# A change to a kernel

A Trainium2 kernel in raw Bass. Each change is traced through the code before it is run; then its result is given, and at the end why.

## The inputs

From the reference program:

~~~python
D_MODEL = 1024
BATCH = 1
SEQ = 1024
DEPTH = 1
HEAD_DIM = 64
ATTN_HEADS_PER_GROUP = 8
DILATED_GROUPS = ((128, 1), (512, 4), (2048, 16))
N_GROUPS = 3
ATTN_WIDTH = ATTN_HEADS_PER_GROUP * HEAD_DIM
N_ATTN_HEADS = N_GROUPS * ATTN_HEADS_PER_GROUP
QBLOCK = 128
N_BUCKETS = 32
MAX_DISTANCE = 2048
RWKV_HEADS = 8
RWKV_HEAD_SIZE = 64
RWKV_WIDTH = RWKV_HEADS * RWKV_HEAD_SIZE
DECAY_LORA = 64
AAA_LORA = 64
GN_EPS = 64e-5
RMS_EPS = 1e-6
QKV_COLS = 3 * N_GROUPS * ATTN_WIDTH
OFF_ATTN_GATE = QKV_COLS
OFF_RWKV = OFF_ATTN_GATE + ATTN_WIDTH
RWKV_SHIFT_COLS = 3 * RWKV_WIDTH + DECAY_LORA + AAA_LORA
OFF_RWKV_GATE = OFF_RWKV + RWKV_SHIFT_COLS
OFF_MERGE = OFF_RWKV_GATE + RWKV_WIDTH
IN_COLS = OFF_MERGE + 2 * D_MODEL
DEPTH_2 = 2
N_A_LAYERS = DEPTH_2 // 2
N_B_LAYERS = DEPTH_2 - N_A_LAYERS
CHUNK = 128
A_WIDTH = 2 * D_MODEL
A_GROUPS = 8
A_GROUP_CH = A_WIDTH // A_GROUPS
N_Q_HEADS = D_MODEL // HEAD_DIM
N_KV_HEADS = 4
Q_PER_KV = N_Q_HEADS // N_KV_HEADS
def setup_inputs(seed=0):
    out = dict(first_inputs(seed))
    for name, value in second_inputs(seed + 1).items():
        if name != "x":
            out[name + "_2"] = value
    return out
def setup_inputs(seed=0):
    import zlib
    import numpy as np
    out = dict(_drawn_inputs(seed))
    spreads = {}
    factors = {'rwkv_ln_b': 5.25, 'a_ln_g_2': 2.926, 'a_ln_b_2': 6.997}
    for name, (base, spread) in spreads.items():
        noise = np.random.default_rng([zlib.crc32(name.encode()), seed]).standard_normal(out[name].shape)
        drawn = base * np.exp(spread * noise) if base else spread * noise
        out[name] = __import__('jax').numpy.asarray(drawn.astype(out[name].dtype))
    for name, factor in factors.items():
        out[name] = (out[name] * factor).astype(out[name].dtype)
    return out
~~~

## The kernel

This version passes the check below. Parts that the changes do not touch are left out, as marked.

~~~python
from contextlib import ExitStack
import math
import numpy as np
import concourse.bass as bass
from concourse import mybir
F32 = mybir.dt.float32
F32R = mybir.dt.float32r
ALU = mybir.AluOpType
ACT = mybir.ActivationFunctionType
P = 128
T = 1024
D = 1024
HALF = 512
KT = D // P
PAIRS = 4
GROUPS = 3
DILATION = (1, 4, 16)
ATTN = 512
C = 64
NCH = T // C
LINE = 384
OFF_Q, OFF_K, OFF_V = 0, 1536, 3072
OFF_ZA, OFF_R, OFF_RK, OFF_RV, OFF_LORA, OFF_ZR = 4608, 5120, 5632, 6144, 6656, 6784
OFF_GA, OFF_GR = 7296, 8320
AW = 2048
QP = 8
FAR = 1e30
EPS = 1e-6
GN_EPS = 64e-5
KB = 1024
# ... lines 31 to 61 left out
NCONST = 128 * 4 + 64 * 2 + 64 * 6 + 64 + 128 + 256
class Own:
    def __init__(self, eng, chain):
        self.eng, self.chain, self.count = eng, chain, {}
    def __call__(self, ins, signal=None):
        s, n = signal if isinstance(signal, tuple) else (signal, None)
        s = self.chain if s is None else s
        ins.then_inc(s, 1)
        n = self.count.get(s.name, 0) + 1 if n is None else n
        self.count[s.name] = n
        self.eng.wait_ge(s, n)
def build(nc, d, out, stop=99):
    ctx = ExitStack()
    with ctx:
        base = (nc.sbuf_base + 255) // 256 * 256
        def at(name, kb, shape, dt=F32):
            n = int(np.prod(shape[1:])) * 4
            assert kb * KB + n <= 207 * KB + 512, (name, kb, n)
            return nc.alloc_sbuf_tensor_at(name, list(shape), dt, offset=base + int(kb * KB))
        def sem(name):
            return ctx.enter_context(nc.semaphore(name))
        G = [nc.alloc_psum_tensor(f"gemm{h}", [P, HALF], F32) for h in range(2)]
        S2 = nc.alloc_psum_tensor("scores", [P, 2 * HALF], F32)
        PT2 = nc.alloc_psum_tensor("probs_t", [P, 2 * HALF], F32)
        PV = nc.alloc_psum_tensor("weighted", [P, HALF], F32)
        MB = nc.alloc_psum_tensor("max_rows", [P, HALF], F32)
# ... lines 88 to 97 left out
        mask_a = cst[:, 512:640]
# ... lines 99 to 137 left out
        upw = at("lora_up", 205.5, [P, 512])
        oF = at("o_f32", 96, [P, 8, T])
        lora = at("lora", 96, [P, T])
        rT, bon, rkT = at("r_t", 100, [P, T]), at("bonus", 104, [P, T]), at("rk_t", 108, [P, T])
        AM = at("a_mats", 128, [P, 2, NCH, 3, C])
        BK = at("b_k", 152, [P, NCH, 2, C])
# ... lines 144 to 152 left out
        SV = at("state_and_v", 172.5, [P, 2, 2, NCH, C])
# ... lines 154 to 156 left out
        Aab = at("a_ab", 200.5, [P, NCH, C])
# ... lines 158 to 201 left out
        lines_d = nc.dram_tensor("lines_scratch", (GROUPS, 8, P, LINE), F32).ap()
        oA_d = nc.dram_tensor("attn_out_scratch", (PAIRS, P, T), F32).ap()
        x2_d = nc.dram_tensor("x2_scratch", (P, KT, T), F32).ap()
        gates_d = nc.dram_tensor("gates_scratch", (P, 2 * KT, T), F32).ap()
        x3_d = nc.dram_tensor("x3_scratch", (P, KT, T), F32).ap()
        units = []
        def unit(name, w, rows, col, nk=KT):
            units.append((name, w[rows:rows + nk * P, col:col + P].rearrange("(k p) n -> p k n", p=P), nk))
        w_in = d["w_in"][0]
# ... lines 211 to 215 left out
        U_R = len(units)
# ... lines 217 to 220 left out
        U_SIDE = []
# ... lines 222 to 230 left out
        U_M = len(units)
# ... lines 232 to 235 left out
        U_O = len(units)
        for j in range(KT):
            unit("wo", d["w_out"][0], 0, j * P)
        U_V = len(units)
# ... lines 240 to 242 left out
        U_UZ = len(units)
# ... lines 244 to 246 left out
        U_AO = len(units)
# ... lines 248 to 250 left out
        U_KV = len(units)
# ... lines 252 to 254 left out
        U_QZ = len(units)
# ... lines 256 to 258 left out
        U_BO = len(units)
        for j in range(KT):
            unit("bo", d["b_w_out_2"][0], 0, j * P)
        U_END = len(units)
        outs_before, n = [], 0
        for u in range(U_END):
            outs_before.append(n)
            n += not (U_AO <= u < U_KV and (u - U_AO) % 2 == 0)
        last_unit = {0: 0, 1: U_R, 2: U_M, 3: U_V, 4: U_KV, 5: U_END}.get(stop, U_END)
        def side_plan(total):
            more = (total - 112) // 2
            counts = [("in", 8), ("norm", 4), ("bonus", 16 + more), *((f"amat{f}", 3) for f in range(4)), ("rows", 8 + more),
                      *((f"inv{i}", 2 if i % 2 else 1) for i in range(11)), *((f"scan{i}", 1) for i in range(48))]
            plan, n = {}, 0
            for place, k in counts:
                plan[place] = (n, n + k)
                n += k
            assert n == total
            return plan
        chunk_half = (range(NCH // 2), range(NCH // 2, NCH))
        SIDE = [side_plan(16 * (U_SIDE[p + 1] - U_SIDE[p])) for p in range(PAIRS)]
        quads = [(p, g, t) for p in range(PAIRS) for g in range(GROUPS) for t in range(4)]
        slot_of = {20 * p + 6 * g + 7 + t: c for c, (p, g, t) in enumerate(quads)}
        quad = [(i, i // 2, i % 2) for i in range(4)]
        pairwise = (quad[0], quad[2], quad[1], quad[3])
        v_slot = {20 * p + 6 * g + 7: 3 * p + g for p in range(PAIRS) for g in range(GROUPS)}
        A_SLOTS = 20 * PAIRS
        A_END = 20 * PAIRS + 5
        def key_blocks(g, n):
            first = n == 0 if g == 0 else (n % 2 == 0 if g == 1 else True)
            return (1,) if first else (0, 1)
        def runs(first):
            if first[0] == first[1]:
                return [(slice(0, 4), first[0])]
            return [(slice(i, 4, 2), b0) for i, b0 in enumerate(first)]
        def natural(ap, g, t):
            if g == 0:
                return ap[:, :, 256 * t:256 * t + 256]
            r = DILATION[g]
            return ap.rearrange("p x (l r) -> p x r l", r=r)[:, :, r // 4 * t:r // 4 * (t + 1), :]
        def permuted(ap, g):
            return ap if g == 0 else ap.rearrange("p x (r l) -> p x r l", r=DILATION[g] // 4)
        def perm_half(ap, g, h):
            if g == 0:
                return ap[:, HALF * h:HALF * h + HALF]
            r = DILATION[g]
            n = HALF // r
            return ap.rearrange("p (r l) -> p l r", r=r)[:, n * h:n * h + n, :]
        def nat_half(ap, g):
            return ap if g == 0 else ap.rearrange("p (l r) -> p l r", r=DILATION[g])
        made = {}
        def E(name):
            if name not in made:
                made[name] = sem(name)
            return made[name]
        PART = {"o": 0, "m": 8, "h2": 16, "y": 24, "xn": 40, "ys": 48}
# ... lines 315 to 320 left out
        def wait(eng, name, n):
            if n > 0:
                eng.wait_ge(E(name), n)
        def emptied(u, h):
            return g_evac[h], outs_before[u] + 1
        def wait_full(eng, u, h):
            eng.wait_ge(g_full[h], u + 1)
        @block.sync
        def _(sp):
            for i in range(8):
                sp.dma_start(xt[:, i, :], d["x"][0, i * P:(i + 1) * P, :]).then_inc(E(f"x_in{i // 4}"), 16)
            for u in range(last_unit):
                name, src, nk = units[u]
                if u >= 2:
                    sp.wait_ge(E("w_split"), u - 1)
                sp.dma_start(raw[:, u % 2, 0:nk, :], src).then_inc(w_raw[u % 2], 16)
                if u < U_R and u % 10 in (2, 5, 8):
                    p, g = u // 10, u % 10 // 3
# ... lines 339 to 360 left out
        def _(pool):
            Q = Own(pool, E("pool_chain"))
# ... lines 363 to 380 left out
        def _(pe):
            def gemm_step(u, h, k, hi, lo, start=True, stop_=True):
                nk, s = units[u][2], u % 2
                if k == 0:
# ... lines 385 to 392 left out
                if k == nk - 1:
                    m.then_inc(g_full[h], 1)
            def gemm_half(u, h, hi, lo, ready=None, start=True, stop_=True):
                for k in range(units[u][2]):
                    if ready:
                        ready(k, h)
                    gemm_step(u, h, k, hi, lo, start, stop_)
            def moving(hi, lo):
                return (lambda k, h: hi[:, k, HALF * h:HALF * h + HALF]), (lambda k, h: lo[:, k, HALF * h:HALF * h + HALF])
# ... lines 402 to 404 left out
            for g in range(GROUPS):
                wait(pe, "line_sb", g)
                pe.matmul(PV[0:8, 0:LINE], rb33[:, 8 * g:8 * g + 8], hot_sb[:, g, :], start=True, stop=True).then_inc(E("line_full"), 1)
            wait(pe, "c_in", 16)
            wait(pe, "prm_in", 16 * 17)
# ... lines 410 to 420 left out
            def v_rows(gi):
                u = 10 * (gi // 3) + 3 * (gi % 3) + 2
                for h in range(2):
                    pe.wait_ge(g_evac[h], outs_before[u] + 1)
                wait(pe, "pt_done", 4 * gi)
                for t in range(2):
                    for i in range(4):
                        m = pe.transpose(PT2[:, (4 * t + i) * P:(4 * t + i + 1) * P], vT[:, (4 * t + i) * P:(4 * t + i + 1) * P], ident)
                    m.then_inc(E("v_tr"), 1)
# ... lines 430 to 442 left out
            def transposes(c):
                p, g, t = quads[c]
                pe.wait_ge(E("exp_done"), c + 1)
                wait(pe, "pt_done", c)
                pe.wait_ge(E("v_rows"), 2 * (3 * p + g) + 2)
                for i, hh, ti in quad:
                    for b in key_blocks(g, 2 * t + ti):
                        m = pe.transpose(PT2[:, i * 256 + b * P:i * 256 + b * P + P], prob[:, i, b * P:b * P + P], ident)
                m.then_inc(E("pt_full"), 1)
            def to_rows(out, col):
                for i, hh, ti in pairwise:
                    m = pe.matmul(out[64 * hh:64 * hh + 64, ti * P:ti * P + P], col[:, i:i + 1].to_broadcast([P, 64]), ident, start=True, stop=True)
                return m
# ... lines 456 to 484 left out
            if stop == 1:
                return
            rows2 = (slice(0, 64), slice(64, 128))
            halves = (slice(0, HALF), slice(HALF, T))
            def side(p, place):
                for i in range(*SIDE[p][place]):
                    gemm_step(U_SIDE[p] + i // 16, i // 8 % 2, i % 8, *H1)
            def spread(dst, col, done):
                for n in range(8):
                    for hh, r in enumerate(rows2):
                        m = pe.matmul(dst[r, n * P:n * P + P], stat[:, col + 2 * n + hh:col + 2 * n + hh + 1].to_broadcast([P, C]), ident, start=True, stop=True)
                m.then_inc(E(done), 1)
            def head_sums(src, done):
                for n in range(8):
                    m = pe.matmul(PV[:, 2 * n:2 * n + 2], src[:, n * P:n * P + P], blocks[:, 0:P:C], start=True, stop=True)
                m.then_inc(E(done), 1)
            for u in range(U_R, U_R + 4):
                for h in range(2):
                    gemm_half(u, h, *H1)
            for p in range(PAIRS):
                wait(pe, "lora_tanh", 1)
                wait(pe, "up_in", 32)
                wait(pe, "y_centred", p)
                wait(pe, "y_sq", p)
                for h in range(2):
                    m = pe.matmul(PT2[:, halves[h]], upw[64:128, p * P:p * P + P], lora[64:128, halves[h]], start=True, stop=True)
                m.then_inc(E("a_full"), 1)
                wait(pe, "y_normed", p)
                for h in range(2):
                    m = pe.matmul(S2[:, halves[h]], upw[0:64, p * P:p * P + P], lora[0:64, halves[h]], start=True, stop=True)
                m.then_inc(E("lw_full"), 1)
                side(p, "in")
                wait(pe, "k_sq", p + 1)
                head_sums(ksq, "knorm_full")
                side(p, "norm")
                wait(pe, "lw_tanh", p + 1)
                wait(pe, "kinv", p + 1)
                spread(S2, 112, "kinv_full")
                wait(pe, "rkr", p + 1)
                wait(pe, "a_tanh", p + 1)
                for h in range(2):
                    m = pe.matmul(PT2[:, halves[h]], blocks, rkr[:, halves[h]], start=True, stop=True)
                m.then_inc(E("bonus_full"), 1)
                side(p, "bonus")
                wait(pe, "ak_ready", p + 1)
                wait(pe, "bonus_done", p + 1)
                for f in range(4):
                    hh, cq = f // 2, f % 2
                    if f >= 2:
                        wait(pe, "amat_done", 4 * p + f - 1)
                    for i in range(8):
                        c = 8 * cq + i
                        m = pe.matmul((S2, PT2)[cq][:, i * P:i * P + P], BK[rows2[hh], c, :, :], AM[rows2[hh], hh, c, 0:3:2, :], start=True, stop=True)
                    m.then_inc(E("amat_full"), 1)
                    side(p, f"amat{f}")
                for f in range(4):
                    wait(pe, "bk_rows", 4 * p + f - 1)
                    for i in range(4):
                        m = pe.transpose((PV, MB)[f % 2][:, i * P:i * P + P], BK[:, 4 * f + i, :, :], ident)
                    m.then_inc(E("bk_tr"), 1)
                for f in range(5):
                    wait(pe, "bk_rows", 4 * p + 3 + f % 2)
                    wait(pe, "vr_even", 4 * p + f - 1)
                    wait(pe, "vr_odd", 5 * p + f - 1)
                    for w in range(4 * f, min(4 * f + 4, 17)):
                        m = pe.transpose((PV, MB)[f % 2][:, (w % 4) * P:(w % 4) * P + P], vpad[:, C * w:C * w + P], ident)
                    m.then_inc(E("vr_tr"), 1)
                side(p, "rows")
                wait(pe, "a_level", 6 * p + 1)
                wait(pe, "amat_done", 4 * p + 4)
                for hf in range(2):
                    for c in chunk_half[hf]:
                        for r in rows2:
                            m = pe.matmul(PT2[r, c * C:c * C + C], AmT[r, 0, c, :], ident2[r, :], start=True, stop=True)
                    m.then_inc(E("inv_first"), 1)
                side(p, "inv0")
                for lv in range(1, 6):
                    wait(pe, "a_level", 6 * p + lv + 1)
                    for hf in range(2):
                        wait(pe, "inv_sb", 12 * p + 2 * lv - 1 + hf)
                        for c in chunk_half[hf]:
                            for r in rows2:
                                m = pe.matmul(S2[r, c * C:c * C + C], AmT[r, lv % 2, c, :], Tm[r, c, :], start=True, stop=True)
                        m.then_inc(E("invx_full"), 1)
                    side(p, f"inv{2 * lv - 1}")
                    for hf in range(2):
                        wait(pe, "invx_sb", 10 * p + 2 * lv - 1 + hf)
                        if lv < 5:
                            for c in chunk_half[hf]:
                                for r in rows2:
                                    pe.matmul(PT2[r, c * C:c * C + C], TT[r, c, :], Xs[r, c, :], start=True, stop=True)
                        for c in chunk_half[hf]:
                            for r in rows2:
                                m = pe.matmul(S2[r, c * C:c * C + C], Xs[r, c, :], TT[r, c, :], start=True, stop=True)
                        m.then_inc(E("inv_full"), 1)
                    side(p, f"inv{2 * lv}")
                wait(pe, "vr_even", 4 * p + 4)
                wait(pe, "vr_odd", 5 * p + 5)
                wait(pe, "inv_sb", 12 * p + 12)
                for c in range(NCH):
                    n = NCH * p + c
                    wait(pe, "state", n + 1)
                    for hh, r in enumerate(rows2):
                        m = pe.matmul(PV[r, 0:C], AM[:, hh, c, 0, :], SV[:, hh, 0, c, :], start=True, stop=True)
                    m.then_inc(E("sx_full"), 1)
                    side(p, f"scan{3 * c}")
                    wait(pe, "sx_sb", n + 1)
                    for hh, r in enumerate(rows2):
                        m = pe.matmul(MB[r, 0:C], TT[r, c, :], xs[r, :], start=True, stop=True)
                    m.then_inc(E("su_full"), 1)
                    side(p, f"scan{3 * c + 1}")
                    wait(pe, "su_even", n + 1)
                    wait(pe, "su_odd", n + 1)
                    if c < NCH - 1:
                        for hh, r in enumerate(rows2):
                            m = pe.matmul(PT2[r, 0:C], BKt[:, c, C * hh:C * hh + C], SV[:, hh, 1, c, :], start=True, stop=True)
                        m.then_inc(E("ss_full"), 1)
                    for hh, r in enumerate(rows2):
                        o = S2[r, c * C:c * C + C]
                        pe.matmul(o, SV[:, hh, 0, c, :], AM[:, hh, c, 2, :], start=True, stop=False)
                        m = pe.matmul(o, SV[:, hh, 1, c, :], AM[:, hh, c, 1, :], start=False, stop=True)
                    if c == NCH - 1:
                        m.then_inc(E("y_full"), 1)
                    side(p, f"scan{3 * c + 2}")
                wait(pe, "y_sb", p + 1)
                for h in range(2):
                    m = pe.matmul(PT2[:, halves[h]], centre, yT[:, halves[h]], start=True, stop=True)
                m.then_inc(E("centred_full"), 1)
                wait(pe, "y_sq", p + 1)
# ... lines 614 to 618 left out
            OA, OR = moving(ohi[:, 0:4, :], olo[:, 0:4, :]), moving(ohi[:, 4:8, :], olo[:, 4:8, :])
# ... lines 620 to 625 left out
            def sum_squares(k):
                sums[0] += 1
                wait(pe, "sq", sums[0])
                for i in range(8):
                    m = pe.matmul(PV[:, i:i + 1], sq_buf[k % 2][:, i * P:i * P + P], ones[:, 0:1], start=k == 0 and i == 0, stop=k == KT - 1 and i == 7)
                m.then_inc(E("sq_used"), 1)
            def spread_rstd():
                sums[1] += 1
                wait(pe, "rstd", sums[1])
                for i in range(8):
                    m = pe.matmul(S2[:, i * P:i * P + P], stat[:, 344 + i:345 + i].to_broadcast([P, P]), ident, start=True, stop=True)
                m.then_inc(E("rstd_full"), 1)
            MG = moving(mhi, mlo[:, :, 0, :])
# ... lines 639 to 662 left out
            def v_rows_of(i):
                for h in range(2):
                    pe.wait_ge(g_evac[h], outs_before[U_V + i] + 1)
                wait(pe, "vln_rows", 2 * i)
                for t in range(2):
                    for n in range(4):
                        m = pe.transpose(PT2[:, (4 * t + n) * P:(4 * t + n + 1) * P], vg[:, (4 * t + n) * P:(4 * t + n + 1) * P], ident)
                    m.then_inc(E("vg_tr"), 1)
# ... lines 671 to 700 left out
            def y_ready(k0):
                return lambda k, h: wait(pe, "low_part", PART["y"] + k0 + k + 1)
# ... lines 703 to 718 left out
            XN = moving(xnhi, xnlo)
# ... lines 720 to 729 left out
            def key_blocks2(n):
                return (1,) if n == 0 else (0, 1)
            def scores2(c):
                i, t = c // 4, c % 4
                for h in range(2):
                    pe.wait_ge(g_evac[h], outs_before[U_QZ + 2 * i] + 1)
                wait(pe, "ttr_done", len(quads) + c)
                for x, hh, ti in pairwise:
                    n = 2 * t + ti
                    b0 = key_blocks2(n)[0]
                    r = rows2[hh]
                    m = pe.matmul(S2[:, x * 256 + b0 * P:x * 256 + 256], q2[r, i % 2, n * P:n * P + P], kd[r, i // 2, (n - 1 + b0) * P:(n + 1) * P],
                                  start=True, stop=True)
                m.then_inc(E("s_full"), 1)
            def transposes2(c):
                t = c % 4
                wait(pe, "pn_done", c + 1)
                wait(pe, "pt_done", len(quads) + c)
                for x, hh, ti in quad:
                    for b in key_blocks2(2 * t + ti):
                        m = pe.transpose(PT2[:, x * 256 + b * P:x * 256 + b * P + P], pr2[:, c % 2, x, b * P:b * P + P], ident)
                m.then_inc(E("pt_full"), 1)
            def weighted2(c):
                i, t = c // 4, c % 4
                wait(pe, "pt_done", len(quads) + c + 1)
                wait(pe, "pv_free", len(quads) + c)
                for ti in range(2):
                    n = 2 * t + ti
                    bs = key_blocks2(n)
                    for b in bs:
                        for hh in range(2):
                            m = pe.matmul(PV[rows2[hh], ti * P:ti * P + P], vt2[:, n - 1 + b, 64 * (i // 2):64 * (i // 2) + 64], pts2[:, 2 * hh + ti, b * P:b * P + P],
                                          start=b == bs[0], stop=b == 1)
                m.then_inc(E("pv_full"), 1)
# ... lines 764 to 774 left out
            YS = moving(yshi, yslo)
# ... lines 776 to 790 left out
        def _(dve):
            V = Own(dve, E("dve_chain"))
# ... lines 793 to 812 left out
            def v_rows(gi):
                if gi >= 2:
                    dve.wait_ge(E("pv_full"), 4 * (gi - 1))
                for t in range(2):
                    dve.wait_ge(E("v_tr"), 2 * gi + t + 1)
                    V(v.tensor_copy(vrows[:, gi % 2, 4 * t:4 * t + 4, :], PT2[:, HALF * t:HALF * t + HALF].rearrange("p (n c) -> p n c", n=4)), E("v_rows"))
# ... lines 819 to 892 left out
            for hh in range(2):
                V(v.memset(AM[krows[hh], hh, :, 1, :], 0.0))
            for i, dst in enumerate((lora[:], *raw_of)):
                for h in range(2):
                    dve.wait_ge(g_evac[h], outs_before[U_R + i] + 1)
                V(v.tensor_tensor(dst[:, 1:T], dst[:, 1:T], oF[:, 4 + i, 0:T - 1], ALU.add), E("mixed"))
            for p in range(PAIRS):
                one = slice(p, p + 1)
# ... lines 901 to 918 left out
                wait(dve, "exps", p + 1)
                V(v.tensor_copy(e_end, ec[:, C - 1:T:C]))
                def chunks(ap):
                    return ap.rearrange("p (c t) -> p c t", t=C)
                for hh, r in enumerate(rows2):
                    V(v.tensor_tensor(AM[r, hh, :, 2, :], chunks(rT[r, :]), chunks(ec[r, :]), ALU.mult))
                    V(v.scalar_tensor_tensor(AM[r, hh, :, 0, :], chunks(kk[r, :]), -1.0, chunks(logw[r, :]), ALU.mult, ALU.mult))
                    V(v.tensor_tensor(BK[r, :, hh, :], chunks(kka[r, :]), chunks(cum[r, :]), ALU.mult))
                    V(v.tensor_tensor(BK[r, :, 1 - hh, :], chunks(kmod[r, :]), chunks(cum[r, :]), ALU.mult), E("ak_ready") if hh else None)
                for f in range(4):
                    hh, cq = f // 2, f % 2
                    bank = (S2, PT2)[cq][:].rearrange("p (c x t) -> p c x t", c=8, x=2)
                    cs = slice(8 * cq, 8 * cq + 8)
                    b, k = rows2[hh], krows[hh]
                    def masked(dst, src, m, signal=None):
                        V(v.tensor_tensor(dst, src, m.unsqueeze(1).to_broadcast([64, 8, C]), ALU.mult), signal)
                    wait(dve, "amat_full", 4 * p + f + 1)
                    masked(Aab[b, cs, :], bank[b, :, 0, :], mask_a[b, 0:C])
                    masked(AM[b, hh, cs, 1, :], bank[b, :, 1, :], mask_a[b, C:2 * C])
                    masked(AM[k, hh, cs, 0, :], bank[k, :, 0, :], mask_a[k, 0:C])
                    masked(AM[k, hh, cs, 2, :], bank[k, :, 1, :], mask_a[k, C:2 * C], E("amat_done"))
                for f in range(4):
                    bank = (PV, MB)[f % 2][:].rearrange("p (w x c) -> p w x c", w=4, x=2)
                    wait(dve, "vr_tr", 5 * p + f + 1)
                    for kind in range(2):
                        V(v.tensor_copy(SV[hi_, 0, kind, 4 * f:4 * f + 4, :], bank[hi_, :, 0, :]), E("vr_even") if kind else None)
                wait(dve, "bk_tr", 4 * p + 4)
                def level_of(i):
                    V(v.tensor_tensor(AmT[:, i % 2], Aab[:], level[i].unsqueeze(1).to_broadcast([P, NCH, C]), ALU.mult), E("a_level"))
                eye = ident2.unsqueeze(1).to_broadcast([P, NCH, C])
                level_of(0)
                V(v.tensor_tensor(TT[:], AmT[:, 0], eye, ALU.add))
                level_of(1)
                ch = [slice(8 * hf, 8 * hf + 8) for hf in range(2)]
                bank = [slice(HALF * hf, HALF * hf + HALF) for hf in range(2)]
                def rows(ap, hf):
                    return ap[:, ch[hf]].rearrange("p c t -> p (c t)")
                for hf in range(2):
                    wait(dve, "inv_first", 2 * p + hf + 1)
                    V(v.tensor_tensor(Tm[:, ch[hf]], PT2[:, bank[hf]].rearrange("p (c t) -> p c t", t=C), ident2.unsqueeze(1).to_broadcast([P, 8, C]), ALU.add), E("inv_sb"))
                for lv in range(1, 6):
                    for hf in range(2):
                        wait(dve, "invx_full", 10 * p + 2 * lv - 1 + hf)
                        V(v.tensor_copy(rows(Xs, hf), S2[:, bank[hf]]), E("invx_sb"))
                    if lv < 5:
                        level_of(lv + 1)
                    for hf in range(2):
                        wait(dve, "inv_full", 10 * p + 2 * lv - 1 + hf)
                        if lv < 5:
                            V(v.tensor_tensor(rows(Tm, hf), rows(Tm, hf), PT2[:, bank[hf]], ALU.add))
                        V(v.tensor_tensor(rows(TT, hf), rows(TT, hf), S2[:, bank[hf]], ALU.add), E("inv_sb"))
                V(v.memset(SV[lo_, 0, 0, 0, :], 0.0))
                V(v.memset(SV[hi_, 1, 0, 0, :], 0.0), E("state"))
                for c in range(NCH):
                    n = NCH * p + c
                    wait(dve, "sx_full", n + 1)
                    V(v.tensor_copy(xs[:], PV[:, 0:C]), E("sx_sb"))
                    for hh, r in enumerate(rows2):
                        V(v.tensor_scalar(se[r, :], SV[r, hh, 0, c, :], e_end[r, c:c + 1], None, ALU.mult))
                    wait(dve, "su_full", n + 1)
# ... lines 979 to 1009 left out
            def merged_low(j):
                wait(dve, "high_part", PART["m"] + j + 1)
                V(v.scalar_tensor_tensor(mlo[:, j, 0, :], gates[:, 2 * j + 1, :], 0.5, mhi[:, j, :].bitcast(F32), ALU.mult, ALU.subtract), E("low_part"))
# ... lines 1013 to 1025 left out
            def rstd():
                norms[0] += 1
                col = stat[:, 344:352]
                wait(dve, "sq_used", KT * norms[0])
                V(v.tensor_scalar(col, PV[:, 0:8], 1.0 / D, EPS, ALU.mult, ALU.add), E("norm_var"))
                wait(dve, "norm_sd", norms[0])
                V(v.reciprocal(col, col), E("rstd"))
                wait(dve, "nrs", norms[0])
            h_seen = [0]
            def split_h(scaled, dst_lo, first, hi_buf):
                bufs = (nsq, nsum)
                for k in range(KT + 1):
                    if k < KT:
                        h_seen[0] += 1
                        V(scaled(k, bufs[k % 2][:]), E("h_tmp"))
                    if k:
                        wait(dve, "high_part", first + k)
                        V(v.tensor_tensor(dst_lo[:, k - 1, :], bufs[(k - 1) % 2][:], hi_buf[:, k - 1, :].bitcast(F32), ALU.subtract), E("low_part"))
# ... lines 1044 to 1058 left out
            def gate_z(i):
                for h in range(2):
                    wait(dve, "zg_tanh", 2 * i + h + 1)
                    z = zg[:, HALF * h:HALF * h + HALF]
                    V(v.scalar_tensor_tensor(z, z, 1.0, G[h][:], ALU.add, ALU.mult), emptied(U_UZ + 2 * i + 1, h))
# ... lines 1064 to 1118 left out
            def biased2(c):
                i, t = c // 4, c % 4
                wait(dve, "s_full", len(quads) + c + 1)
                wait(dve, "exp_done", len(quads) + c)
                for x, hh, ti in quad:
                    lo = P if 2 * t + ti == 0 else 0
                    col = c % 2 * 4 + x
                    V(v.tensor_tensor_reduce(out=neg2[:, x, lo:256], in0=S2[:, x * 256 + lo:x * 256 + 256], in1=alibi[:, i % 2, hh, lo:256],
                                             scale=-1.0, scalar=3e38, op0=ALU.add, op1=ALU.min, accum_out=negm[:, col:col + 1]))
                for hh in range(2):
                    cols = slice(c % 2 * 4 + 2 * hh, c % 2 * 4 + 2 * hh + 2)
                    V(v.tensor_scalar(negm[:, cols], negm[:, cols], neg_sink[:, 2 * i + hh:2 * i + hh + 1], None, ALU.min), E("ttr_done") if hh else None)
            def normalised2(c):
                t = c % 4
                wait(dve, "exp_done", len(quads) + c + 1)
                den, es = den2[:, c % 2, 0:4], den2[:, c % 2, 4:8]
                V(v.tensor_tensor(den, den, es, ALU.add))
                V(v.reciprocal(den, den))
                todo = runs((1, 0) if t == 0 else (0, 0))
                for j, (sl, b0) in enumerate(todo):
                    rden = den[:, sl].unsqueeze(2)
                    V(v.tensor_tensor(pr2[:, c % 2, sl, b0 * P:256], pr2[:, c % 2, sl, b0 * P:256], rden.to_broadcast([P, 4 // len(todo), 256 - b0 * P]), ALU.mult),
                      E("pn_done") if j == len(todo) - 1 else None)
            def gated2(c):
                i, t = c // 4, c % 4
                wait(dve, "pv_full", len(quads) + c + 1)
                cs = slice(256 * t, 256 * t + 256)
                V(v.scalar_tensor_tensor(ys[:, i, cs], PV[:, 0:256], 0.5, zs2[:, i % 2, cs], ALU.mult, ALU.mult), E("pv_free"))
# ... lines 1147 to 1175 left out
        def _(act):
            A = Own(act, E("act_chain"))
# ... lines 1178 to 1183 left out
            for n in vectors:
                src = d[n] if n == "kv_norm_g_2" else d[n][0].rearrange("h c -> (h c)") if n == "rwkv_r_k" else d[n][0]
                k = src.shape[0] // P
                dst = prm_rows2[:, :] if n == "a_ln_b_2" else prm_rows[row:row + k, :]
                act.dma_start(dst, src.rearrange("(k p) -> k p", p=P)).then_inc(E("prm_in"), 16)
                n_prm, row = n_prm + 16, row + k
            act.dma_start(sink, d["b_sinks_2"].to_broadcast([P, 16])).then_inc(E("sink_in"), 16)
            for hf in range(2):
                for i in range(4 * hf, 4 * hf + 4):
# ... lines 1193 to 1196 left out
            for g in range(GROUPS):
                wait(act, "line_full", g + 1)
                A(a.activation(lines[:, g, :], PV[0:8, 0:LINE], ACT.Copy), E("line_sb"))
                act.dma_start(lines_d[g], lines[:, g, :].unsqueeze(1).to_broadcast([8, P, LINE])).then_inc(E(f"lines_out{g}"), 16)
            wait(act, "prm_tr", 1)
            A(a.activation(prm[:, 0:129], MB[:, 0:129], ACT.Copy), E("prm_sb"))
# ... lines 1203 to 1218 left out
            def copy_back(c):
                p, g, t = quads[c]
                act.wait_ge(E("pt_full"), c + 1)
                wait(act, "pv_full", c)
                todo = runs([key_blocks(g, 2 * t + ti)[0] for ti in range(2)])
                src = PT2[:].rearrange("p (n k) -> p n k", n=4)
                for j, (sl, b0) in enumerate(todo):
                    A(a.activation(ptsb[:, sl, b0 * P:256], src[:, sl, b0 * P:256], ACT.Copy), E("pt_done") if j == len(todo) - 1 else None)
            def exps(c):
                p, g, t = quads[c]
                act.wait_ge(E("ttr_done"), c + 1)
                wait(act, "pt_full", c)
                wait(act, "pv_full", c - 3)
                for i, hh, ti in quad:
                    lo = key_blocks(g, 2 * t + ti)[0] * P
                    col = c % 4 * 4 + i
                    A(a.activation(prob[:, i, lo:256], negl[:, i, lo:256], ACT.Exp, bias=negm[:, col:col + 1], scale=-1.0, accum_out=den1[:, col:col + 1]),
                      E("exp_done") if i == 3 else None)
# ... lines 1237 to 1265 left out
            if stop == 1:
                return
            act.dma_start(upw[0:64, :], d["rwkv_w_up"][0]).then_inc(E("up_in"), 16)
            act.dma_start(upw[64:128, :], d["rwkv_a_up"][0]).then_inc(E("up_in"), 16)
            lo_, hi_ = slice(0, 64), slice(64, 128)
            def raw_half(u, h, dst, mixed_sb, col):
                cs = slice(HALF * h, HALF * h + HALF)
                wait_full(act, u, h)
                A(a.activation(dst[:, cs], G[h][:], ACT.Copy, scale=less_mix[:, col:col + 1]))
                A(a.activation(mixed_sb[:, cs], G[h][:], ACT.Copy, scale=mix[:, col:col + 1]), emptied(u, h))
            def side_out(p, place):
                i0, i1 = SIDE[p][place]
                for e in range(i0 // 8, i1 // 8):
                    ui, h = e // 2, e % 2
                    u = U_SIDE[p] + ui
                    if u == U_SIDE[p + 1] - 1:
                        wait_full(act, u, h)
                        wait(act, "gate_out", 16 * (2 * (3 * p + 3) if p < PAIRS - 1 else 4 * KT))
                        A(a.activation(oF[:, 4 + p, HALF * h:HALF * h + HALF], G[h][:], ACT.Tanh, scale=0.5), E("zr_tanh"))
                    elif p < PAIRS - 1 and ui >= 3:
                        wait(act, "ak_ready", p + 1)
                        wait(act, "mixed_next", 3 * p + ui - 3)
                        if ui == 5:
                            wait(act, "vr_tr", 5 * p + 5)
                        raw_half(u, h, raw_of[ui - 3], oF[:, 5 + p, :], 4 * (ui - 3) + p + 1)
                    else:
                        n = 2 * (3 * p + ui) + h
                        buf = oF[:, 4 + p, 0:HALF]
                        wait_full(act, u, h)
                        wait(act, "gate_out", 16 * n)
                        A(a.activation(buf, G[h][:], ACT.Tanh, scale=0.5), emptied(u, h))
                        act.dma_start(gates_d[:, 3 * p + ui, HALF * h:HALF * h + HALF], buf).then_inc(E("gate_out"), 16)
            for h in range(2):
                raw_half(U_R, h, lora, oF[:, 4, :], 12)
            for i in range(3):
                for h in range(2):
                    raw_half(U_R + 1 + i, h, raw_of[i], oF[:, 5 + i, :], 4 * i)
                if i == 0:
                    wait(act, "mixed", 1)
                    A(a.activation(lora[0:64, :], lora[0:64, :], ACT.Tanh), E("lora_tanh"))
            half_rate = -0.5 * math.exp(-0.5)
            for p in range(PAIRS):
# ... lines 1308 to 1312 left out
                A(a.activation(ksq[:], rkT[:], ACT.Square, scale=chan["rwkv_k_k"][:, one]), E("k_sq"))
                wait(act, "a_full", p + 1)
                A(a.activation(aT[:], PT2[:], ACT.Tanh, bias=half_a0[:, one], scale=0.5), E("a_tanh"))
                A(a.activation(kgain[:], aT[:], ACT.Identity, bias=less_k_a[:, one], scale=half_k_a[:, one]), E("k_gain"))
                wait(act, "lw_full", p + 1)
                A(a.activation(logw[:], S2[:], ACT.Tanh, bias=half_w0[:, one], scale=0.5), E("lw_tanh"))
                A(a.activation(logw[:], logw[:], ACT.Copy, bias=half_rate, scale=half_rate), E("logw"))
                A(a.activation(aT[:], aT[:], ACT.Copy, bias=0.5, scale=0.5), E("a_sig"))
                side_out(p, "in")
                wait(act, "knorm_sb", p + 1)
                A(a.activation(stat[:, 112:128], stat[:, 112:128], ACT.Sqrt), E("k_sqrt"))
                wait(act, "cum", p + 1)
                A(a.activation(ec[:], cum[:], ACT.Exp))
                A(a.activation(logw[:], logw[:], ACT.Exp))
                A(a.activation(cum[:], cum[:], ACT.Exp, scale=-1.0), E("exps"))
                side_out(p, "norm")
                side_out(p, "bonus")
                for f in range(4):
                    side_out(p, f"amat{f}")
                for f in range(4):
                    wait(act, "bk_tr", 4 * p + f + 1)
                    A(a.activation(BKt[:, 4 * f:4 * f + 4, :], (PV, MB)[f % 2][:].rearrange("p (n c) -> p n c", n=4), ACT.Copy), E("bk_rows"))
                for f in range(5):
                    bank = (PV, MB)[f % 2][:].rearrange("p (w x c) -> p w x c", w=4, x=2)
                    wait(act, "vr_tr", 5 * p + f + 1)
                    w0, w1 = 4 * f, min(4 * f + 4, 17)
                    s0 = 1 if w0 == 0 else 0
                    for kind in range(2):
                        A(a.activation(SV[lo_, 1, kind, w0 + s0 - 1:w1 - 1, :], bank[lo_, s0:w1 - w0, 1, :], ACT.Copy), E("vr_odd") if kind else None)
                side_out(p, "rows")
                for i in range(11):
                    side_out(p, f"inv{i}")
                if p == PAIRS - 1:
                    wait(act, "inv_sb", 12 * PAIRS)
                    for k in range(4):
                        act.dma_start(oA[k][:], oA_d[k]).then_inc(E("oa_in"), 16)
                for c in range(NCH):
                    side_out(p, f"scan{3 * c}")
                    wait(act, "su_full", NCH * p + c + 1)
                    A(a.activation(SV[hi_, 1, 1, c, :], MB[hi_, 0:C], ACT.Copy), E("su_odd"))
                    side_out(p, f"scan{3 * c + 1}")
                    side_out(p, f"scan{3 * c + 2}")
                wait(act, "y_full", p + 1)
                A(a.activation(yT[:], S2[:], ACT.Copy), E("y_sb"))
# ... lines 1357 to 1364 left out
            if stop == 2:
                o_dbg = nc.dram_tensor("o_dbg", (P, 4, T), F32).ap()
# ... lines 1367 to 1384 left out
            sq_n = [0, 0]
            def square(src, k):
                sq_n[0] += 1
                wait(act, "sq_used", sq_n[0] - 2)
                A(a.activation(sq_buf[k % 2][:], src[:, k, :], ACT.Square), E("sq"))
            def root():
                sq_n[1] += 1
                wait(act, "norm_var", sq_n[1])
                A(a.activation(stat[:, 344:352], stat[:, 344:352], ACT.Sqrt), E("norm_sd"))
                wait(act, "rstd_full", sq_n[1])
                A(a.activation(nrs[:], S2[:], ACT.Copy), E("nrs"))
            def product_tile(u, dst, j):
                for h in range(2):
                    wait_full(act, u, h)
                    A(a.activation(dst[:, j, HALF * h:HALF * h + HALF], G[h][:], ACT.Copy), emptied(u, h))
                square(dst, j)
            h_n = [0]
            def high_parts(dst):
                for k in range(KT):
                    h_n[0] += 1
                    wait(act, "h_tmp", h_n[0])
                    A(a.activation(dst[:, k, :], (nsq, nsum)[k % 2][:], ACT.Copy), E("high_part"))
# ... lines 1407 to 1420 left out
            act.dma_start(wsr[:], d["a_w_s_2"][0].rearrange("g t s -> t g s")).then_inc(E("ws_in"), 16)
            act.dma_start(bsb[:], d["a_b_s_2"][0:1].to_broadcast([P, 8, P])).then_inc(E("ws_in"), 16)
            for i in range(16):
                wait(act, "vg_tr", 2 * i)
# ... lines 1425 to 1477 left out
            def copy_back2(c):
                wait(act, "pt_full", len(quads) + c + 1)
                wait(act, "pv_full", len(quads) + c)
                src = PT2[:].rearrange("p (n k) -> p n k", n=4)
                todo = runs((1, 0) if c % 4 == 0 else (0, 0))
                for j, (sl, b0) in enumerate(todo):
                    A(a.activation(pts2[:, sl, b0 * P:256], src[:, sl, b0 * P:256], ACT.Copy), E("pt_done") if j == len(todo) - 1 else None)
            def exps2(c):
                i, t = c // 4, c % 4
                wait(act, "ttr_done", len(quads) + c + 1)
                wait(act, "pt_full", len(quads) + c - 1)
                for x, hh, ti in quad:
                    lo = P if 2 * t + ti == 0 else 0
                    col = c % 2 * 4 + x
                    A(a.activation(pr2[:, c % 2, x, lo:256], neg2[:, x, lo:256], ACT.Exp, bias=negm[:, col:col + 1], scale=-1.0, accum_out=den2[:, c % 2, x:x + 1]))
                for hh in range(2):
                    cols = slice(c % 2 * 4 + 2 * hh, c % 2 * 4 + 2 * hh + 2)
                    A(a.activation(den2[:, c % 2, 4 + 2 * hh:6 + 2 * hh], negm[:, cols], ACT.Exp, bias=sink[:, 2 * i + hh:2 * i + hh + 1]),
                      E("exp_done") if hh else None)
# ... lines 1497 to 1526 left out
_INS = ["x", "pre_norm_gain", "w_in", "rel_bias", "rwkv_shift_mix", "rwkv_w0", "rwkv_w_up", "rwkv_a0", "rwkv_a_up", "rwkv_k_k", "rwkv_k_a",
# ... lines 1528 to 1530 left out
def kernel(**inputs):
# ... lines 1532 to 1538 left out
    for name, a in [*((n, inputs[n]) for n in _INS), ("shape_consts", packed), ("bucket_hot", hot)]:
        a = _np.ascontiguousarray(a)
        arrays[f"in_{name}"] = a
        aps[name] = nc.dram_tensor(f"in_{name}", a.shape, _mybir.dt.from_np(a.dtype), kind="ExternalInput").ap()
    out = nc.dram_tensor("out_0", (1, T, D), F32, kind="ExternalOutput").ap()
# ... lines 1544 to 1547 left out
~~~

## The check

Each version is built for the chip and then run in the instruction-level simulator with its race detector on. The run must end, and the outputs must be finite and agree with the reference within bounds. A version can fail by a data race, a semaphore race, a deadlock, NaN or inf, wrong values, a read of memory that it has not written, or a refusal by the build. The simulator fills memory that was never written with NaN and refuses most reads of bytes that still belong to an earlier tile.

## Change 1, to the kernel above

~~~diff
--- before.py
+++ after.py
@@ -267,8 +267,8 @@
         last_unit = {0: 0, 1: U_R, 2: U_M, 3: U_V, 4: U_KV, 5: U_END}.get(stop, U_END)
         def side_plan(total):
             more = (total - 112) // 2
-            counts = [("in", 8), ("norm", 4), ("bonus", 16 + more), *((f"amat{f}", 3) for f in range(4)), ("rows", 8 + more),
-                      *((f"inv{i}", 2 if i % 2 else 1) for i in range(11)), *((f"scan{i}", 1) for i in range(48))]
+            counts = [("in", 4), ("norm", 4), ("bonus", 8 + more), *((f"amat{f}", 2) for f in range(4)), ("rows", 2 + more),
+                      *((f"inv{i}", 3) for i in range(22)), *((f"scan{i}", 1 if i % 3 < 1 else 0) for i in range(48)), ("tail", 4)]
             plan, n = {}, 0
             for place, k in counts:
                 plan[place] = (n, n + k)
@@ -557,7 +557,7 @@
                         for r in rows2:
                             m = pe.matmul(PT2[r, c * C:c * C + C], AmT[r, 0, c, :], ident2[r, :], start=True, stop=True)
                     m.then_inc(E("inv_first"), 1)
-                side(p, "inv0")
+                    side(p, f"inv{hf}")
                 for lv in range(1, 6):
                     wait(pe, "a_level", 6 * p + lv + 1)
                     for hf in range(2):
@@ -566,7 +566,7 @@
                             for r in rows2:
                                 m = pe.matmul(S2[r, c * C:c * C + C], AmT[r, lv % 2, c, :], Tm[r, c, :], start=True, stop=True)
                         m.then_inc(E("invx_full"), 1)
-                    side(p, f"inv{2 * lv - 1}")
+                        side(p, f"inv{4 * lv - 2 + hf}")
                     for hf in range(2):
                         wait(pe, "invx_sb", 10 * p + 2 * lv - 1 + hf)
                         if lv < 5:
@@ -577,7 +577,7 @@
                             for r in rows2:
                                 m = pe.matmul(S2[r, c * C:c * C + C], Xs[r, c, :], TT[r, c, :], start=True, stop=True)
                         m.then_inc(E("inv_full"), 1)
-                    side(p, f"inv{2 * lv}")
+                        side(p, f"inv{4 * lv + hf}")
                 wait(pe, "vr_even", 4 * p + 4)
                 wait(pe, "vr_odd", 5 * p + 5)
                 wait(pe, "inv_sb", 12 * p + 12)
@@ -1340,7 +1340,7 @@
                     for kind in range(2):
                         A(a.activation(SV[lo_, 1, kind, w0 + s0 - 1:w1 - 1, :], bank[lo_, s0:w1 - w0, 1, :], ACT.Copy), E("vr_odd") if kind else None)
                 side_out(p, "rows")
-                for i in range(11):
+                for i in range(22):
                     side_out(p, f"inv{i}")
                 if p == PAIRS - 1:
                     wait(act, "inv_sb", 12 * PAIRS)
~~~

### Trace

1. The diff by hunk.
   - `side_plan`: new step counts per place, `inv` places 11 to 22, scan steps only where `i % 3 < 1`, and a new place `("tail", 4)`.
   - PE, first inverse product: `side(p, "inv0")` becomes `side(p, f"inv{hf}")` inside the `hf` loop.
   - PE, X product: `inv{4 * lv - 2 + hf}` inside the `hf` loop.
   - PE, square product: `inv{4 * lv + hf}` inside the `hf` loop.
   - ACT: `for i in range(11)` becomes `range(22)` around `side_out`.
   - Touched: PSUM `G[0]`, `G[1]`, semaphores `g_full`, `g_evac`, and the order of side GEMM steps. No buffer or shape changes.

2. Does `assert n == total` hold? Pairs 0 to 2 have three gate units, three raw units and one zr unit, so total is 16*7 = 112 and `more` = 0. New sum: 4 + 4 + 8 + 4*2 + 2 + 22*3 + 16*1 + 4 = 112. The last pair has seven gates and zr (the 32 halves in `4 * KT` are sixteen gate units, nine of them earlier), so total is 128, `more` = 8, and the sum is 112 + 16 = 128. The assert holds.

3. Do the PE names cover `inv0` to `inv21`? First product: 0, 1. lv=1: 2, 3, then 4, 5. lv=3: 10, 11, then 12, 13. lv=5: 18, 19, then 20, 21. All 22 appear once in rising order, and ACT's `range(22)` matches. This closes.

4. Do both engines agree on where a half ends, with places now cutting halves? For p=0: in 0-4, norm 4-8, bonus 8-16, amat0..3 16-24, rows 24-26, inv0 26-29, inv1 29-32, and so on to inv21 ending at 92. `side_out` runs `range(i0 // 8, i1 // 8)`: in gives none, norm gives e=0, bonus e=1, amat3 e=2, inv1 e=3. Each e is taken where PE issues its k=7, so ACT never asks for a half ahead of that place. This closes for every place that both engines visit.

5. Scan: place `scan{3c}` is 92+c to 93+c; the other two are empty. c=0: step 92. c=3: steps 95-96, e=11. c=11: 103-104, e=12. c=15: 107-108. Tail is 108-112, which gives e=13.

6. Who issues `tail`? The diff adds no `side(p, "tail")` and no `side_out(p, "tail")`. Could an unprinted line hold one? Both functions index `SIDE[p][place]`; the old plan had no key `tail`, so such a call in the passing kernel would have raised a KeyError. The diff touches no other place, so nothing issues steps 108 to 111.

7. What those steps are: for p=0, i=108..111 gives unit `U_SIDE[0] + 6`, h = 108//8 % 2 = 13 % 2 = 1, k = 4..7. So the zr unit's second half gets k=0..3 only. `if k == nk - 1: m.then_inc(g_full[h], 1)` needs k=7, so `g_full[1]` misses an increment for this unit. On ACT, e=13 is skipped too, so the `zr_tanh` signal for h=1 is not given.

8. Consequence in pair 1, supposing it is reached. `wait_full` is `eng.wait_ge(g_full[h], u + 1)`, a count over all units so far. For u = `U_SIDE[1]`, h=1 (bonus, e=1), ACT waits for u+1 while at most u increments can have come from units up to u. Unit u+1's half on `G[1]` could supply the missing one only if PE went on past an unevacuated bank. The entry wait in `gemm_step` is left out, but `emptied` names `g_evac[h], outs_before[u] + 1` as the count that frees a bank, and the zr half yields no tanh for its consumer to gate on. The consumer of `zr_tanh` is also left out; its second half for pair 0 has no producer in time.

9. Even if PE ran on, the last pair closes the question: its steps 124-127 are also dropped, so `g_full[1]` ends short and later units' `wait_full(u, 1)` can never all be met. Every schedule stops.

10. Remaining place: raw units ui=3..5 now fall mostly in the inv places rather than scan. `raw_half` is guarded by `ak_ready`, `mixed_next` and, for ui=5, `vr_tr` at 5p+5, which PE raises before `side(p, "rows")`. The producer of `mixed_next` is left out; were it in the scan, ACT would also block earlier, with the same kind of failure.

11. Forecast: the build's assert passes, then the run stops with ACT waiting on `g_full[1]` or another engine on pair 0's missing zr half. The missing increment is certain on every schedule; no race printed here comes before it. A deadlock is expected.

Verdict before the run: it deadlocks (chance of passing: 3 in 100).

### Result

The version deadlocked.

~~~text
DeadlockException: Deadlock detected!
simulate(): machine quiescent with 44 timeline(s) still parked — deadlock:
  core 0 I-20257: parked on SemWait { wait: SyncWait { sync_type: semaphore, id: 222, ant_name: Some("zr_tanh"), wait_mode: sem_ge_imm, wait_value: Some(2), wait_reg: None }, receive_overhead_ns: 7 }
  core 0 I-24913: parked on SemWait { wait: SyncWait { sync_type: semaphore, id: 223, ant_name: Some("y_var"), wait_mode: sem_ge_imm, wait_value: Some(1), wait_reg: None }, receive_overhead_ns: 8 }
  core 0 I-314: parked on SemWait { wait: SyncWait { sync_type: semaphore, id: 110, ant_name: Some("w_split"), wait_mode: sem_ge_imm, wait_value: Some(53), wait_reg: None }, receive_overhead_ns: 0 }
  core 0 I-7019: parked on SemWait { wait: SyncWait { sync_type: semaphore, id: 175, ant_name: Some("y_rstd"), wait_mode: sem_ge_imm, wait_value: Some(1), wait_reg: None }, receive_overhead_ns: 29 }
[cut]
~~~

## Trying a fix

Steps 6 and 7 hold: nothing issues `("tail", 4)`. The message's `zr_tanh` wait for 2 is pair 0's second zr half; the waits shown on `y_var`, `y_rstd` and `w_split` likely follow. The list is cut. Both engines need the place, after their scan loops, as before.

~~~diff
--- before.py
+++ after.py
@@ -607,4 +607,5 @@
                         m.then_inc(E("y_full"), 1)
                     side(p, f"scan{3 * c + 2}")
+                side(p, "tail")
                 wait(pe, "y_sb", p + 1)
                 for h in range(2):
@@ -1353,4 +1354,5 @@
                     side_out(p, f"scan{3 * c + 1}")
                     side_out(p, f"scan{3 * c + 2}")
+                side_out(p, "tail")
                 wait(act, "y_full", p + 1)
                 A(a.activation(yT[:], S2[:], ACT.Copy), E("y_sb"))
~~~

Steps 108 to 111 (124 to 127 in the last pair) now raise `g_full[1]`, and `side_out` takes e=13 (15) before `y_full`, the order that the old `scan47` had. PE gives `y_full` before the tail, whose k=4 to 7 need no new bank, so no cycle arises. Pair 0 got past its raw halves in the inverse. The remaining risk is a left-out order or race in pairs 1 to 3, and it looks small. Chance of passing: 87 in 100.

The patched version passed the check.

The pass confirms that calling `tail` on both engines cures the fault and keeps the new plan. The patched version was not run on a chip. "Pair 0 got past its raw halves in the inverse" is not exact: e=11 ends at step 96, in `scan9`. That it got past them rested on left-out waiters.

## Why change 1 failed

The rule comes from the code: every step that `side_plan` counts needs a place which PE visits, and ACT must visit each place in which a half ends, as one does in `tail`. Before the change the plan's names were just those the loops called, up to `scan47`, so the sum in `assert n == total` was also the number of steps issued. A chip would hang too (not run); the Trainium skill's page "Debugging Trainium Hangs" lists unsatisfiable semaphore waits among hang causes.

The trace in hindsight. Steps 6 and 7 decided it, and they hold. Step 6 rested soundly on the KeyError that an earlier `tail` call would have raised. Step 11 offered two stopping points; the message shows the second, the missing zr half of pair 0, so step 8's stop in pair 1 was not what the message shows. Steps 8 and 10 leaned on left-out lines: the entry wait of `gemm_step`, the `zr_tanh` consumer and the producer of `mixed_next`. The first run settles that a consumer waits for both zr halves. The pass of the patched version settles that the order of `mixed_next` does not block the new places, wherever its producer stands.

To carry over. When a plan of work steps gains a named place, check that every engine for which that place holds work calls that name; a total that still sums correctly shows only that the steps are planned, not that they are issued.
